# A change to a kernel

A Trainium2 kernel in raw Bass. Each change is traced through the code before it is run; then its result is given, and at the end why.

## The inputs

From the reference program:

~~~python
D_MODEL = 1024
BATCH = 1
SEQ = 1024
DEPTH = 1
DEC_BATCH = 8
DEC_SEQ = 4
PAST_LEN = 8192
PAGE_SIZE = 128
N_BRANCH = 4
BRANCH_W = D_MODEL // 2
CONV_A_W = 3
A_GROUPS = 8
RET_HEADS = 4
RET_DK = BRANCH_W // RET_HEADS
RET_DV = BRANCH_W // RET_HEADS
ROPE_BASE = 10000.0
CONV_C_W = 31
C_GROUPS = 8
ML_HEADS = 4
ML_DK = BRANCH_W // ML_HEADS
CHUNK = 128
EPS = 1e-6
N_IN = 16 * BRANCH_W + 2 * ML_HEADS + N_BRANCH * D_MODEL
kernel_name = "hybrid_gated_parallel_conv_retnet_conformer_mlstm_step"
_drawn_inputs = setup_inputs
def setup_inputs(seed: int = 0) -> dict:
    key = jax.random.key(seed)
    ks = jax.random.split(key, 24)
    W = BRANCH_W
    f32 = jnp.float32
    def nrm(k, shape, s):
        return jax.random.normal(k, shape, f32) * s
    return {
        "x_prompt": nrm(ks[0], (BATCH, SEQ, D_MODEL), 1.0),
        "x_sample": nrm(ks[1], (DEC_BATCH, DEC_SEQ, D_MODEL), 1.0),
        "state_conv_a": nrm(ks[2], (DEPTH, DEC_BATCH, CONV_A_W - 1, W), 1.0),
        "state_ret": nrm(ks[3], (DEPTH, DEC_BATCH, RET_HEADS, RET_DK, RET_DV), 0.1),
        "state_conv_c": nrm(ks[4], (DEPTH, DEC_BATCH, CONV_C_W - 1, W), 1.0),
        "state_mlstm_C": nrm(ks[5], (DEPTH, DEC_BATCH, ML_HEADS, ML_DK, ML_DK), 0.1),
        "state_mlstm_n": nrm(ks[6], (DEPTH, DEC_BATCH, ML_HEADS, ML_DK), 0.1),
        "state_mlstm_m": nrm(ks[7], (DEPTH, DEC_BATCH, ML_HEADS), 1.0),
        "norm_g": 1.0 + nrm(ks[8], (DEPTH, D_MODEL), 0.05),
        "w_in": nrm(ks[9], (DEPTH, D_MODEL, N_IN), D_MODEL ** -0.5),
        "conv_a_w": nrm(ks[10], (DEPTH, CONV_A_W, W), CONV_A_W ** -0.5),
        "conv_c_w": nrm(ks[11], (DEPTH, CONV_C_W, W), CONV_C_W ** -0.5),
        "conv_c_b": nrm(ks[12], (DEPTH, W), 0.02),
        "ln_c_g": 1.0 + nrm(ks[13], (DEPTH, W), 0.05),
        "ln_c_b": nrm(ks[14], (DEPTH, W), 0.02),
        "ret_gn_g": 1.0 + nrm(ks[15], (DEPTH, W), 0.05),
        "ml_gn_g": 1.0 + nrm(ks[16], (DEPTH, W), 0.05),
        "ml_gate_b": jnp.concatenate([nrm(ks[17], (DEPTH, ML_HEADS), 0.1),
                                      jnp.linspace(3.0, 6.0, ML_HEADS, dtype=f32)[None, :]
                                      + nrm(ks[18], (DEPTH, ML_HEADS), 0.1)], axis=-1),
        "w_br": nrm(ks[19], (DEPTH, N_BRANCH, W, D_MODEL), W ** -0.5),
        "w_out": nrm(ks[20], (DEPTH, D_MODEL, D_MODEL), D_MODEL ** -0.5),
        "final_g": 1.0 + nrm(ks[21], (D_MODEL,), 0.05),
    }
def setup_inputs(seed=0):
    import zlib
    import numpy as np
    out = dict(_drawn_inputs(seed))
    spreads = {}
    factors = {'conv_c_b': 8.0, 'ln_c_g': 5.531, 'ln_c_b': 32.543, 'ret_gn_g': 4.073, 'ml_gn_g': 3.991}
    for name, (base, spread) in spreads.items():
        noise = np.random.default_rng([zlib.crc32(name.encode()), seed]).standard_normal(out[name].shape)
        drawn = base * np.exp(spread * noise) if base else spread * noise
        out[name] = __import__('jax').numpy.asarray(drawn.astype(out[name].dtype))
    for name, factor in factors.items():
        out[name] = (out[name] * factor).astype(out[name].dtype)
    return out
~~~

## The kernel

This version passes the check below. Parts that the changes do not touch are left out, as marked.

~~~python
from contextlib import ExitStack
import concourse.bass as bass
from concourse import mybir
F32 = mybir.dt.float32
F32R = mybir.dt.float32r
ALU = mybir.AluOpType
ACT = mybir.ActivationFunctionType
P = 128
D = 1024
KD = D // P
TP, NB, TS = 1024, 8, 4
NS = NB * TS
T = TP + NS
BLK = T // 3
SBK = T // 4
W = 512
HEADS = 4
CH = TP // P
# ... lines 19 to 21 left out
EXTW = TP + CW - 1 + NB * (TS + CW - 1)
CUEW = TP + AW - 1 + NB * (TS + AW - 1)
RING = 2
BANKS = 6
KP = 3
PARTS = (slice(0, 3), slice(3, 6), slice(6, 8))
# ... lines 28 to 34 stand in the diff
C_ID = 0
C_INT, C_WS, C_INTS, C_WSS, C_DEC, C_DECS, C_BM = 128, 132, 136, 140, 144, 148, 152
C1 = 160
C_TRI, C_MSK, C_TRIS, C_MSKS = 0, 128, 256, 288
C2 = 320
def make_plan():
    units, plan = [], []
    def phase(group, tasks):
        first, at = len(units), 0
        units.extend(group)
        blocks = [(u, b) for u in range(first, len(units)) for b in range(3)]
# ... lines 46 to 61 left out
    def attention(hd):
        t = [[("a", hd, 0)]]
        t += [[("b", hd, c - 1), ("a", hd, c)] for c in range(1, CH)]
        t += [[("b", hd, CH - 1), ("as", hd)], [("bs1", hd), ("pn", hd)], [("bs2", hd)],
              [("pr", hd)], [], [("pt", hd, 0)], [("pt", hd, 1)]]
        return t
# ... lines 68 to 72 left out
        return [("rq", cols(2048, h), h + 4), ("rk", cols(2560, h), h + 4), ("rv", cols(3072, h), h + 4)]
    def z(hd):
        return [("z", cols(7680, hd) if hd < 4 else cols(3584, hd - 4), hd)]
# ... lines 76 to 85 stand in the diff
            phase(mlstm(1), spread(attention(0), 1, 1.55))
        else:
            phase(late(mlstm(h), z(h - 1)), spread(attention(h - 1), 0, 2.05))
    for h in range(4):
        steps = attention(h + 3)
        tasks = spread(steps[:6], 0, 2)
        for x, step in zip((12, 13, 14, 15, 17, 18, 19, 22, 23), steps[6:]):
            tasks.setdefault(x, []).extend(step)
        if h:
            for i, x in enumerate((3, 7, 11, 13, 16, 19)):
                tasks.setdefault(x, []).append(("comb", h - 1, i))
            for c in range(3):
# ... lines 98 to 111 stand in the diff
    pairs = []
    rest = iter(gate_units[PLAIN_GATES:])
    def gate_pair():
        a, b = next(rest), next(rest)
        return ("g", (a, b), (("wg", a), ("wg", b)))
    def glu(g):
        return ("cvcg", g, (cols(4096, g), cols(4608, g)))
    def conv_a(g):
        return ("acau", g, (cols(512, g), cols(1024, g)))
    def out_a(g):
        return ("abaz", g, (cols(0, g), cols(1536, g)))
    def out_c(g):
        return ("cz", g, (cols(5120, g), cols(5120, g + 1)))
    late_tasks = {0: [("hist", 1), ("ahist",)], 1: [("t4", k) for k in range(4)]}
# ... lines 126 to 132 stand in the diff
        at = 14 * len(pairs)
        if kind[0] == "cvcg":
            tasks_at(at + 16, ("ext_out", kind[1]))
# ... lines 136 to 142 left out
        before = pairs[-1][0] if pairs else None
        free = {"cvcg": (0, 1, 2, 5, 6, 9, 10), "acau": (0, 1, 2, 5, 6, 9, 10), "abaz": (0, 1, 2, 5, 6)}.get(
            kind[0], (2, 6, 10, 11, 12, 13) if before == "acau" else (0, 1, 2, 5, 6, 9, 10, 11, 12, 13))
# ... lines 146 to 149 left out
    nw = len(pairs)
    first_pair = {("cvcg", g): w for w, (kind, g, _) in enumerate(pairs) if kind == "cvcg"}
    spots = [(w, s) for w, slots in enumerate(room) for s in slots]
    for g in range(4):
        for i in range(1, CW):
# ... lines 155 to 157 left out
            tasks_at(s, *([("tap0", g)] if i == 1 else []), ("tap", g, i))
            if i == 8:
                tasks_at(spots.pop(0)[1], ("tap_s", g))
# ... lines 161 to 174 stand in the diff
    spl, loads, users = [], [], {}
    order = iter([("win", w, i) for w in range(nw) for i in range(7)])
    queue = []
    ready = {0: None, 1: None, 2: None}
    def push_loads():
        while queue and queue[0][1] in ready:
            src, slot = queue.pop(0)
            plan_out.append(("load", len(loads), ready.pop(slot)))
            loads.append((src, slot))
            at_load[src] = len(loads) - 1
    def emit_split(item):
        plan_out.append(("split", len(spl)))
        at_split[item] = len(spl)
        spl.append(item)
        if item[0] == "win":
            if item[2] in (4, 5):
                ready[loads[at_load[("win", item[1], item[2] - 4)]][1]] = len(spl) - 1
        else:
            ready[loads[at_load[item]][1]] = len(spl) - 1
        push_loads()
    plan_out, at_load, at_split = [], {}, {}
    for n in range(n1):
        queue.append((("plain", n), n % 2))
    cyc = [n1 % 2, (n1 + 1) % 2, 2]
    for q in range(2 * nw):
# ... lines 200 to 207 stand in the diff
        if s[0] != "unit_end":
            plan_out.append(s)
            continue
# ... lines 211 to 226 stand in the diff
        slot_of[tile] = cycle[t % 6]
        prev[tile] = tiles[t - 6] if t >= 6 else None
    outs = [(n, j) for n in ORDER for j in range(KD)]
    final = {slot_of[t]: t for t in tiles[-6:]}
    pcyc = sorted(range(4), key=lambda s: tiles.index(final[s]))
# ... lines 232 to 235 left out
    for i, m in ((0, 12), (1, 13), (2, 14), (3, 21), (4, 22)):
        sequence.insert(sequence.index(("p", m)) + 1, ("keep", i))
# ... lines 238 to 251 left out
    at = 0
# ... lines 253 to 299 left out
def place(u, b):
    return 2 * b + u if u < 2 else 3 * u + b
# ... lines 302 to 362 left out
        for which, tp in EATS[kind].get((s[2], s[3]), ()):
# ... lines 364 to 369 left out
def gate_stores():
    use, pieces, by_sig = [0] * NT, {}, {}
    for (w, which, tp), idx in sorted(SIG.items(), key=lambda x: x[1]):
        kind, units, _ = PAIRS[w]
        if kind == "g":
            unit, blk = units[which // 20], 2 * tp + (which % 10 - 1)
# ... lines 376 to 396 left out
def hybrid_step(nc, xT, xtok, ngain, wa, wg, wi, wb, wo, vec, fg, gbias, c1, c2, decay, rot, ah, chist, m0, st,
                y, sa_p, sa_s, sc_p, sc_s, o_p, o_s, om_p, om_s):
    ctx = ExitStack()
    with ctx:
        base = -(-nc.sbuf_base // 32) * 32
        spot = [base]
        def at(name, shape, dt, offset):
            return nc.alloc_sbuf_tensor_at(name, shape, dt, offset=offset)
# ... lines 405 to 411 left out
        def sem(name):
            return ctx.enter_context(nc.semaphore(name))
        h_at = spot[0]
        h_hi = sb("h_hi", [P, KD, T], F32R)
        h_lo = sb("h_lo", [P, KD, T], F32R)
        acc_at = spot[0]
        acc = sb("acc", [P, KD, T])
# ... lines 419 to 437 left out
        eps = sb("eps", [P, 1])
        ng = sb("ng", [P, KD])
        ss = sb("ss", [P, 9, 2])
# ... lines 441 to 479 left out
        so = sb("so", [P, CH + 1, P])
# ... lines 481 to 541 left out
        wx_lo = [at(f"wx_lo{i}", [P, D], F32R, a + 4 * D) for i, a in enumerate(wx_at)]
        spot[0] = o_at
        xr = [sb(f"xr{i}", [P, D]) for i in range(2)]
        yt = [sb(f"yt{i}", [P, D]) for i in range(2)]
        yo = [sb(f"yo{i}", [P, D]) for i in range(2)]
        fgb = sb("fgb", [P, D])
        squares = sb("squares", [P, D])
        assert spot[0] <= o_at + 8 * HEADS * T
        assert max(att_end, set_at + 32 * D) <= nc.sbuf_usable_end, (att_end, x_at)
        bank = [ctx.enter_context(nc.psum_tensor(f"bank{i}", [P, 512], F32)) for i in range(BANKS)]
        sums_ps = ctx.enter_context(nc.psum_tensor("sums_ps", [P, 1024], F32))
# ... lines 553 to 558 stand in the diff
        xt_in = [sem(f"xt_in{i}") for i in range(6)]
        const_in = sem("const_in")
        w_in = [sem(f"w_in{i}") for i in range(3)]
# ... lines 562 to 585 left out
        freed = {"A": sem("freed_by_act"), "V": sem("freed_by_dve")}
# ... lines 587 to 591 left out
        total = sem("total")
# ... lines 593 to 596 left out
        sel_ready = sem("sel_ready")
# ... lines 598 to 607 left out
        gate_pe = sem("gate_pe")
        gate_dve = sem("gate_dve")
        gate_act = sem("gate_act")
# ... lines 611 to 646 left out
        xr_in = [sem(f"xr_in{i}") for i in range(2)]
        fin_hi = sem("fin_hi")
        fin_lo = sem("fin_lo")
        y_pe = sem("y_pe")
        y_sum = sem("y_sum")
        y_sq = sem("y_sq")
        y_act = sem("y_act")
        y_rec = sem("y_rec")
# ... lines 655 to 657 left out
        y_out = [sem(f"y_out{i}") for i in range(2)]
# ... lines 659 to 663 left out
        def seg(c):
            return slice(c * P, c * P + P) if c < CH else slice(TP, T)
# ... lines 666 to 708 left out
        def split_src(item):
# ... lines 710 to 716 left out
            first, second = stage_of(("win", w, 0)), stage_of(("win", w, 1))
# ... lines 718 to 723 left out
        def walk(handlers):
            for step in PLAN:
                if step[0] in handlers:
                    handlers[step[0]](*step[1:])
# ... lines 728 to 742 left out
            def wait(self):
                self.eng.wait_ge(self.s, self.n)
        @block.sync
        def _(sp):
            def load(q, after):
                item, slot = LOADS[q]
                ap = load_of(item)
                if after is not None:
                    sp.wait_ge(lo_done, after + 1)
                sp.dma_start(stage[slot][:, 0:ap.shape[-1]], ap).then_inc(w_in[slot], 16)
            for i in range(6):
                b, k0 = i // 2, 4 * (i % 2)
                sp.dma_start(xt[:, b, k0:k0 + 4, :], xT[b, :, k0:k0 + 4, :]).then_inc(xt_in[i], 16)
                if i == 1:
                    sp.dma_start(ng[:, :], ngain).then_inc(ng_in, 16)
                    sp.dma_start(cst[:, :], c1).then_inc(ident_in, 16)
                    load(0, None)
                    load(1, None)
# ... lines 761 to 770 stand in the diff
                    sp.wait_ge(freed["A"], FREED[("blk", u, b)][1])
                    sp.dma_start(g_rows[UNITS[u][2], :, tok(b)], gp[x % 2][:, :]).then_inc(gp_out[x % 2], 16)
            def prod(w, i, tp):
                if PAIRS[w][0] == "g" and signed("g", i):
                    idx = SIG[(w, SIG_AT[i], tp)]
                    unit, blk_, _ = GATE_OF[idx]
                    sp.wait_ge(sgt_ready, idx + 1)
                    sp.dma_start(g_rows[unit, :, sub(blk_)], sgt[idx % NT][:, :]).then_inc(g_out[idx % NT], 16)
            def oload(n, k):
                if n == 0 and k == 0:
                    sp.wait_ge(o_out, 16 * 16)
                    for s in ext_out:
                        sp.wait_ge(s, 64)
                    sp.wait_ge(misc_out, 64)
                if n and k == 0:
                    sp.wait_ge(blk_done, ALL_PRODUCTS)
                sp.dma_start(o_raw[n][:, k, :], o_rows[4 * ORDER[n] + k]).then_inc(o_in[k], 16)
            def gload(x):
# ... lines 789 to 791 left out
                if unit in PLAIN_GATE:
                    if b == 0:
                        for i in range(2):
                            sp.wait_ge(gp_out[i], 16 * (3 * PLAIN_GATES // 2))
                elif b == 0:
                    for slot, use in GATE_PIECES[unit]:
                        sp.wait_ge(g_out[slot], 16 * use)
                if x == 3:
                    sp.wait_ge(sgt_ready, len(SIG))
                if x == 48:
                    sp.wait_ge(blk_done, DONE[("pblk", 7, 2)])
                if piece_use(x) > 1:
                    sp.wait_ge(piece_used, x - (6 if x < 48 else 5) + 1)
                sp.dma_start(piece[piece_slot(x)][:, :], g_rows[unit, :, tok(b)]).then_inc(piece_in[piece_slot(x)], 16)
            walk({"load": load, "blk": blk, "prod": prod, "oload": oload, "gload": gload})
# ... lines 807 to 816 stand in the diff
                for _ in range(n):
                    pe.matmul(bank[4][:, 0:P], ones[:, :], ones[:, :], start=True, stop=True)
            def square_sums(b):
                pe.wait_ge(total, b + 1)
                for j in range(4):
                    mm = pe.matmul(tb[0:CK, 4 * b + j:4 * b + j + 1], sq[b % 2][:, 0, CK * j:CK * j + CK], ones[:, 0:1],
                                   start=True, stop=True)
                mm.then_inc(ss_done, 1)
            def spread_row(b):
                if b == 0:
                    pe.wait_ge(ident_in, 16)
                pe.wait_ge(recip_done, b + 1)
                for j in range(4):
                    mm = pe.matmul(rows[b][:, CK * j:CK * j + CK], rcol[:, 4 * b + j:4 * b + j + 1].to_broadcast([CK, P]),
# ... lines 831 to 842 stand in the diff
                    pe.wait_ge(*last[n_bank])
            def blk(u, b, half):
# ... lines 845 to 852 stand in the diff
                take(n % BANKS)
# ... lines 854 to 861 stand in the diff
                    if k in (0, 3, 6):
                        pe.wait_ge(hl_dve, 3 * b + k // 3 + 1)
                    pe.matmul(out, if_tile[:, k, :], h_hi[:, k, tok(b)], start=(k == 0), stop=False)
                    mm = pe.matmul(out, if_tile[:, k, :], h_lo[:, k, tok(b)], start=False, stop=(k == KD - 1))
                if half:
                    mm.then_inc(blk_done, 1)
            def blk_half(u, b, half):
# ... lines 869 to 872 left out
                for k in range(4 * half, 4 * half + 4):
                    hi = w_hi[u % RING][:, k * P:(k + 1) * P]
                    lo = w_lo[u % RING][:, k * P:(k + 1) * P]
# ... lines 876 to 878 left out
                    mm = pe.matmul(out, lo, h_hi[:, k, tok(b)], start=False, stop=(k == KD - 1))
                if half:
                    mm.then_inc(blk_done, 1)
            def prod(w, i, tp):
                kind, n = PAIRS[w][0], 2 * w + tp + 1
                tile = ("win", w, i)
# ... lines 885 to 917 left out
                first = i in (P1, P6, P5)
                for k in range(4):
                    hi, lo = hi_t[:, k * P:(k + 1) * P], lo_t[:, k * P:(k + 1) * P]
                    pe.matmul(out, hi, a_hi(k), start=(first and k == 0), stop=False, skip_group_check=True)
                    pe.matmul(out, hi, a_lo(k), start=False, stop=False, skip_group_check=True)
                    mm = pe.matmul(out, lo, a_hi(k), start=False, stop=(k == 3), skip_group_check=True)
                mm.then_inc(blk_done, 1)
            def pblk(m, b):
                n, nb = m // KD, (3 * m + b) % BANKS
                tile = ("p", m)
                if b == 0:
                    pe.wait_ge(lo_done, AT_SPLIT[tile] + 1)
                    if m % KD == 0:
                        pe.wait_ge(olo_done, 4 * n + 4)
                take(nb)
                e, c = FREED[("pblk", m, b)]
                last[nb] = (freed[e], c)
                out, hi_t, lo_t = bank[nb][:, 0:BLK], t_hi[SLOT_OF[tile]], t_lo[SLOT_OF[tile]]
                for k in range(4):
                    hi, lo = hi_t[:, k * P:(k + 1) * P], lo_t[:, k * P:(k + 1) * P]
                    pe.matmul(out, hi, o_hi[n][:, k, tok(b)], start=(k == 0), stop=False)
# ... lines 939 to 951 stand in the diff
                pe.matmul(tb[0:NS, 160:164], cst2[0:NS, C_TRIS:C_TRIS + NS], lf[0:NS, 32:36], start=True,
                          stop=True).then_inc(gate_pe, 1)
            def m4():
                pe.wait_ge(gate_dve, 4)
                pe.transpose(pb[0:32, 0:P], aa[:, 0:32], ident)
                pe.transpose(pb[0:32, P:2 * P], ff[:, 0:32], ident)
                pe.transpose(pb[0:4, 256:288], aa[0:NS, 32:36], ident[0:NS, 0:NS])
                pe.transpose(pb[0:4, 288:320], ff[0:NS, 32:36], ident[0:NS, 0:NS]).then_inc(gate_pe, 1)
            def m5():
                pe.wait_ge(gate_dve, 5)
                pe.matmul(tb[0:1, 0:32], cm[1][:, P - 1:P], ident[0:32, 0:32], start=True, stop=True)
                pe.matmul(tb[0:1, 32:64], ft[:, P - 1:P], ident[0:32, 0:32], start=True, stop=True).then_inc(gate_pe, 1)
            def m6():
# ... lines 965 to 968 left out
                for h in range(HEADS):
                    mm = pe.matmul(tb[:, 192 + 8 * h:200 + 8 * h], ident[0:4, h:h + 1].to_broadcast([4, P]), dms[:, :],
                                   start=True, stop=True)
                mm.then_inc(gate_pe, 1)
            def m7():
                pe.wait_ge(gate_dve, 7)
                pe.transpose(pb[:, 0:32], nm[:, :], ident[0:32, 0:32])
                for i in range(3):
                    mm = pe.transpose(pb[0:NS, 32 + 4 * i:36 + 4 * i], rs[:, i, :], ident[0:4, 0:4])
                mm.then_inc(gate_pe, 1)
            def mws():
                pe.wait_ge(gate_dve, 8)
                for h in range(HEADS):
                    mm = pe.matmul(pb[0:NS, h * NS:(h + 1) * NS], ident[0:4, h:h + 1].to_broadcast([4, NS]), rs[:, 0, :],
# ... lines 983 to 1034 left out
            def state_half(hd, half):
                e = width(hd)
                for i in range(4):
                    out = tb[:, 129 * i:129 * i + e] if i < 3 else pb[:, 258:258 + e]
                    mm = pe.matmul(out, kx[:, 4 * half + i, :], v1s[:, 0:e], start=True, stop=True)
                mm.then_inc(upd_ready, 1)
# ... lines 1041 to 1043 left out
            def pt(hd, half):
                pe.wait_ge(norm_done, hd + 1)
                if half == 0:
                    pe.wait_ge(upd_done, 2 * hd + 2)
                    for g, t in ((0, tb), (1, pb)):
                        for c in range(4):
                            mm = pe.transpose(t[:, c * P:(c + 1) * P], rt[:, 4 * g + c, 0:P], ident)
                        mm.then_inc(pt_ready, 1)
                else:
                    pe.wait_ge(pt_used, 3 * hd + 1)
                    pe.transpose(tb[:, 0:NS], rt[0:NS, CH, 0:P], ident[0:NS, 0:NS]).then_inc(pt_ready, 1)
            def lnm(b):
                pe.wait_ge(pt_used, 24)
                pe.wait_ge(ln_dve, 4 * b + 1)
                pe.matmul(tb[:, 0:BLK], ones[:, :], lnsq[:, 0, :], start=True, stop=True).then_inc(ln_pe, 1)
# ... lines 1059 to 1070 stand in the diff
                    take(2 * i + 1)
                if i >= 4:
                    pe.wait_ge(y_sum, 2 * (i - 3))
                for q in range(2):
                    out = ring[2 * (i % 4) + q][:, :]
                    for k in range(KD):
                        if i == 0 and q == 1 and k == 2:
                            pe.wait_ge(lo_done, NSPL)
                        t, cols = 4 * q + k // 2, slice(512 * (k % 2), 512 * (k % 2) + 512)
                        if t < 6:
# ... lines 1081 to 1086 stand in the diff
                    mm.then_inc(y_pe, 1)
        @block.scalar
        def _(act):
            own = Chain(act, act_step)
            def split(s):
                item = SPL[s]
                kind = item[0]
                if kind == "win":
                    w, i = item[1:]
                    if i in (P1, P2):
                        loaded(act, ("win", w, 0))
                    elif i == P4:
                        loaded(act, ("win", w, 1))
                    else:
                        act.wait_ge(wsum_done, 4 * w + {P5: 1, P6: 2, P7: 3, P3: 4}[i])
                else:
                    loaded(act, item)
                if kind == "plain" and item[1] >= RING:
                    act.wait_ge(blk_done, DONE[("blk", item[1] - RING, 2)])
                elif kind != "plain" and PREV[item] is None:
                    if SLOT_OF[item] >= 4:
                        act.wait_ge(upd_done, 16)
                    else:
                        act.wait_ge(blk_done, DONE[("blk", NU - 2 + (SLOT_OF[item] // 2 + NU) % 2, 2)])
                elif kind != "plain":
                    prev = PREV[item]
                    act.wait_ge(blk_done, DONE[("prod",) + prev[1:] + (1,)] if prev[0] == "win" else DONE[("pblk", prev[1], 2)])
                if item in (("keep", 3), ("keep", 4)):
                    act.wait_ge(piece_used, 48)
                if item == ("keep", 5):
                    act.wait_ge(acc_final, 1)
                act.activation(dst_of(item)[0], split_src(item), ACT.Copy).then_inc(hi_done, 1)
            def square(i):
# ... lines 1120 to 1123 left out
                act.activation(sq[b % 2][:, k0:k0 + 4, :], xt[:, b, k0:k0 + 4, :], ACT.Square).then_inc(sq_done, 1)
            def root(b):
                act.wait_ge(ss_done, b + 1)
                act.activation(rcol[:, 4 * b:4 * b + 4], tb[0:CK, 4 * b:4 * b + 4], ACT.Sqrt, scale=0.5,
                               bias=eps[0:CK, :]).then_inc(sqrt_done, 1)
            def upper(b, i):
                act.wait_ge(hn_dve, 3 * b + i + 1)
                ks = PARTS[i]
                act.activation(h_hi[:, ks, tok(b)], xt[:, b, ks, :], ACT.Copy).then_inc(hh_done, 1)
            act.wait_ge(ones_set, 4)
            own(act.activation(ss[:, 0, 1:2], eps[:, :], ACT.Sqrt))
# ... lines 1135 to 1144 stand in the diff
            square(4)
            root(1)
            square(5)
# ... lines 1148 to 1158 left out
            def blk(u, b):
                kind, _, info = UNITS[u]
                n = place(u, b)
                ps = bank[n % BANKS][:, 0:BLK]
# ... lines 1163 to 1165 left out
                if kind == "if":
# ... lines 1167 to 1170 left out
                    act.activation(gif[IFW - IFC:IFW, tok(b)], ps[IFW - IFC:IFW, :], ACT.Copy).then_inc(freed["A"], 1)
                elif kind in ("mq", "mo", "rv"):
                    hd = info
                    dst = {"mq": qkv[hd % 2][:, 0], "mo": ob[hd % 2][:, :], "rv": qkv[hd % 2][:, 2]}[kind]
                    act.activation(dst[:, tok(b)], ps, ACT.Copy).then_inc(freed["A"], 1)
                    if kind in ("mo", "rv") and b == 2:
                        act.wait_ge(freed["A"], FREED[("blk", u, b)][1])
                        act.sem_inc(qkv_act, 1)
                elif kind == "z":
                    if b == 0 and 3 <= info < 7:
                        act.wait_ge(qkv_dve, info + 2)
                    sigmoid_to_sg(u, b, ps)
                elif kind == "cv":
                    act.activation(cb[:, tok(b)], ps, ACT.Copy).then_inc(freed["A"], 1)
                elif kind == "cg":
                    sigmoid_to_sg(u, b, ps)
                    act.wait_ge(sg_ready, SGN[(u, b)] + 1)
                    act.sem_inc(freed["A"], 1)
                elif kind == "g":
                    m = GN[(u, b)]
# ... lines 1191 to 1199 stand in the diff
                own.wait()
                act.activation(ef[:, :], ef[:, :], ACT.Ln, bias=1.0).then_inc(gate_act, 1)
            def m7():
                act.wait_ge(gate_dve, 8)
                act.activation(ex[:, :, :], ex[:, :, :], ACT.Exp).then_inc(gate_act, 1)
                act.activation(decs[:, :, :], decs[:, :, :], ACT.Exp).then_inc(gate_act, 1)
            def mw(c):
                act.wait_ge(gate_dve, 9 + c)
                act.activation(wt[:, c, :, :], wt[:, c, :, :], ACT.Exp).then_inc(gate_act, 1)
            def mws():
                act.wait_ge(gate_dve, 17)
                act.activation(wts[:, :, :], wts[:, :, :], ACT.Exp).then_inc(gate_act, 1)
            def a(hd, c):
# ... lines 1213 to 1219 left out
                else:
                    act.wait_ge(gate_act, 13)
# ... lines 1222 to 1264 left out
            def prod(w, i, tp):
# ... lines 1266 to 1306 left out
            def osplit(n, k):
                act.wait_ge(o_in[k], 16 * (n + 1))
                act.activation(o_hi[n][:, k, :], o_raw[n][:, k, :], ACT.Copy).then_inc(ohi_done, 1)
            def tap0(g):
# ... lines 1311 to 1319 left out
                act.activation(conv_ps, ext[g % 2][:, 0:TP], ACT.Identity, scale=vc[:, g, V_CW:V_CW + 1],
                               bias=vc[:, g, V_CB:V_CB + 1]).then_inc(tap0_done, 1)
# ... lines 1322 to 1327 left out
            def lns(b):
                act.wait_ge(ln_pe, 2 * b + 2)
                act.activation(pb[:, 0:BLK], pb[:, 0:BLK], ACT.Sqrt, bias=eps[:, :]).then_inc(ln_act, 1)
            def ln3a(g):
                act.wait_ge(ln_dve, 12 + g)
                act.activation(sl[:, :], cc[g][:, :], ACT.Sigmoid, scale=vc[:, g, V_LG:V_LG + 1],
                               bias=vc[:, g, V_LB:V_LB + 1]).then_inc(ln_act, 1)
            def blk_end(u, b, half):
                if half:
                    blk(u, b)
            def fin_first(part):
                act.wait_ge(blk_done, DONE[("pblk", BRANCH_LAST[2], 2)])
# ... lines 1340 to 1353 stand in the diff
                    fin(i + 2)
# ... lines 1355 to 1366 stand in the diff
        def _(pool):
            def sums(w, pair):
                first, second = stage_of(("win", w, 0)), stage_of(("win", w, 1))
                if pair == 0:
                    if w == 0:
                        pool.wait_ge(upd_done, 16)
                    loaded(pool, ("win", w, 1))
                    pool.tensor_tensor(wsum[0][:, :], second[:, 0:W], second[:, W:D], ALU.add).then_inc(wsum_done, 1)
                    loaded(pool, ("win", w, 0))
                    pool.wait_ge(wsum_done, 4 * w + 1)
                    pool.tensor_tensor(wsum[1][:, :], wsum[0][:, :], first[:, 0:W], ALU.subtract).then_inc(wsum_done, 1)
                else:
                    pool.tensor_tensor(second[:, 0:W], first[:, 0:W], second[:, 0:W], ALU.subtract).then_inc(wsum_done, 1)
                    pool.wait_ge(wsum_done, 4 * w + 2)
                    pool.tensor_tensor(wsum[1][:, :], first[:, W:D], wsum[1][:, :], ALU.subtract).then_inc(wsum_done, 1)
            def split(s):
                item = SPL[s]
                if item[0] == "win" and item[2] == P1:
                    sums(item[1], 0)
                hi, lo = dst_of(item)
                pool.wait_ge(hi_done, s + 1)
                pool.tensor_tensor(lo, split_src(item), hi.bitcast(F32), ALU.subtract).then_inc(lo_done, 1)
                if item[0] == "win" and item[2] == P5:
                    sums(item[1], 1)
            pool.memset(ones[:, :], 1.0 / W).then_inc(ones_set, 1)
            pool.memset(eps[:, :], EPS).then_inc(ones_set, 1)
            pool.memset(if_tile.bitcast(F32), 0.0).then_inc(ones_set, 1)
            pool.memset(gif[:, :], 0.0).then_inc(ones_set, 1)
            def total_of(b):
                q, n = sq[b % 2], 4 * (b - 1)
                for i in range(2):
                    h = q[:, 4 * i:4 * i + 4, :]
                    pool.wait_ge(sq_done, 2 * b + i + 1)
                    pool.tensor_tensor(h[:, 0:2, :], h[:, 0:2, :], h[:, 2:4, :], ALU.add).then_inc(pool_step, 1)
                    pool.wait_ge(pool_step, n + 2 * i + 1)
# ... lines 1402 to 1410 stand in the diff
                pool.wait_ge(upd_done, 2 * hd + 2)
                pool.dma_start(o_s[hd], smp[:, :, :]).then_inc(smp_out, 16)
                pool.wait_ge(cn_final, 2 * hd + 2)
# ... lines 1414 to 1426 left out
            def comb_split(k, c):
                pool.wait_ge(comb_hi, 3 * k + c + 1)
                pool.tensor_tensor(c_lo[c][:, k, :, :], c_raw[c][:, k, :, :], c_hi[c][:, k, :, :].bitcast(F32),
                                   ALU.subtract).then_inc(comb_lo, 1)
            def t4(k):
                pool.wait_ge(t4_hi, k + 1)
                pool.tensor_tensor(h4(h_lo, k, 1), pairs2(t4f[k][:, :]), h4(h_hi, k, 1).bitcast(F32), ALU.subtract).then_inc(t4_lo, 1)
            def osplit(n, k):
                pool.wait_ge(ohi_done, 4 * n + k + 1)
                pool.tensor_tensor(o_lo[n][:, k, :], o_raw[n][:, k, :], o_hi[n][:, k, :].bitcast(F32),
                                   ALU.subtract).then_inc(olo_done, 1)
            def state_out(g):
# ... lines 1439 to 1441 left out
                pool.dma_start(sc_p[:, g], e[:, TP:TP + CW - 1]).then_inc(ext_out[g % 2], 16)
# ... lines 1443 to 1462 left out
            def blk(u, b, half):
# ... lines 1464 to 1473 left out
            def m7():
# ... lines 1475 to 1477 left out
            def m6():
# ... lines 1479 to 1491 left out
        def _(dve):
# ... lines 1493 to 1500 left out
            def reciprocal(b):
                dve.wait_ge(sqrt_done, b + 1)
                dve.reciprocal(rcol[:, 4 * b:4 * b + 4], rcol[:, 4 * b:4 * b + 4]).then_inc(recip_done, 1)
# ... lines 1504 to 1554 left out
            def blk(u, b, half):
# ... lines 1556 to 1559 left out
                ps = bank[n % BANKS][:, 0:BLK]
# ... lines 1561 to 1618 left out
            def prod(w, i, tp):
# ... lines 1620 to 1735 left out
            def gated_part(w, which, tp):
                kind, info, _ = PAIRS[w]
                ps = bank[{11: 0, 21: 2, 12: 4}[which] + tp][:, 0:SBK]
# ... lines 1739 to 1766 left out
            def comb4(k):
# ... lines 1768 to 1779 left out
            def pblk(m, b):
                x = 3 * m + b
                n, j = m // KD, OUTS[m][1]
                ps, gate = bank[x % BANKS][:, 0:BLK], piece[piece_slot(x)][:, :]
# ... lines 1784 to 1797 left out
            def m1():
                dve.wait_ge(gate_pe, 1)
                own(dve.tensor_copy(gg[:, 0:CH, :], tb[:, 0:64].rearrange("p (c g) -> p c g", g=8)))
                own(dve.tensor_copy(gg[0:NS, CH, :], tb[0:NS, 64:72]))
                own.wait()
                dve.sem_inc(gate_dve, 1)
# ... lines 1804 to 1807 left out
            def m2():
# ... lines 1809 to 1816 left out
            def m3():
# ... lines 1818 to 1824 left out
            def m4():
# ... lines 1826 to 1857 left out
            def m5():
# ... lines 1859 to 1868 left out
            def m6():
# ... lines 1870 to 1877 left out
            def m7():
# ... lines 1879 to 1893 left out
            def mw(c):
# ... lines 1895 to 1903 left out
            def mws():
# ... lines 1905 to 2089 left out
            def as_(hd):
                a(hd, CH)
            def fin_first(part):
# ... lines 2093 to 2106 stand in the diff
            for i in range(9):
                if i + 2 < 9:
                    fin(i + 2)
                dve.wait_ge(xr_in[i % 2], 16 * (i // 2 + 1))
                if i >= 2:
# ... lines 2112 to 2125 stand in the diff
    log_g = np.log1p(-(2.0 ** (-5.0 - np.arange(HEADS))))
    t = np.arange(P)
    ts = np.arange(NS) % TS
# ... lines 2129 to 2214 left out
~~~

## The check

Each version is built for the chip and then run in the instruction-level simulator with its race detector on. The run must end, and the outputs must be finite and agree with the reference within bounds. A version can fail by a data race, a semaphore race, a deadlock, NaN or inf, wrong values, a read of memory that it has not written, or a refusal by the build. The simulator fills memory that was never written with NaN and refuses most reads of bytes that still belong to an earlier tile. The race detector takes semaphore waits and drains, with what follows from them, as order. Queue order serves between TensorE's matmuls and transposes, except in the row-tile case below; on another engine it does not order a compute instruction's write after an earlier compute instruction's read, whatever the distance. It also counts as data races, when nothing orders them, two engines on one PSUM bank and 32-partition quadrant, reads included; two matmuls from different row tiles of one tiling mode into one bank and quadrant; and two Pool instructions in which different Q7 cores both read or both write the same 16 partitions, the cores being counted from each operand's start partition. A wait on an engine's compute instruction covers its earlier compute instructions. Most reads of SBUF or PSUM bytes last written under another tensor's name are refused, padding included.

## Change 1, to the kernel above

~~~diff
--- before.py
+++ after.py
@@ -28,7 +28,7 @@
 CK = BLK // 4
 IFC, IFW = 8, 40
 ORDER = (1, 3, 0, 2)
-PLAIN_GATES = 4
+PLAIN_GATES = 2
 NT = 4
 V_CW, V_AW, V_CB, V_LG, V_LB, V_RG, V_MG = 0, 31, 34, 35, 36, 37, 38
 NV = 39
@@ -76,10 +76,11 @@
     def late(group, late_unit):
         return group[:2] + late_unit + group[2:]
     gate_units = [n * KD + j for n in ORDER for j in range(KD)]
-    gates = {10: [("m1",)], 11: [("m2",)], 14: [("m3",)], 15: [("m4",)], 19: [("m5",)], 22: [("m6",)], 24: [("m7",)]}
+    gates = {10: [("m0", 0)], 11: [("m0", 3)], 12: [("m0", 6), ("m1",)], 13: [("m2",)], 16: [("m3",)], 17: [("m4",)], 21: [("m5",)],
+             24: [("m6",)], 26: [("m7",)]}
     for c in range(0, CH, 2):
-        gates[28 + c // 2] = [("mw", c), ("mw", c + 1)]
-    gates[32] = [("mws",)]
+        gates[30 + c // 2] = [("mw", c), ("mw", c + 1)]
+    gates[34] = [("mws",)]
     phase([("if", ("wi", 0), 0)] + mlstm(0)[:2] + z(0) + mlstm(0)[2:], gates)
     for h in range(1, 4):
         if h == 1:
@@ -98,14 +99,14 @@
                 tasks.setdefault((20, 22, 23)[c], []).append(("comb_split", h - 1, c))
         phase(late(ret(h), z(h + 3)), tasks)
     tasks = {}
-    for x, step in zip((0, 1, 2, 4, 5, 6, 8, 9, 11, 13, 15, 17, 18, 20, 21), attention(7)):
+    for x, step in zip((0, 1, 2, 4, 5, 6, 8, 9, 11, 13, 15, 16, 17, 18, 19), attention(7)):
         tasks.setdefault(x, []).extend(step)
     for i in range(6):
         tasks.setdefault(2 * i + 1, []).append(("comb", 3, i))
     for c in range(3):
         tasks.setdefault(14 + 2 * c, []).append(("comb_split", 3, c))
     for k in range(4):
-        tasks.setdefault(24 + 3 * k, []).append(("comb4", k))
+        tasks.setdefault((20, 22, 24, 26)[k], []).append(("comb4", k))
     glu0 = [("cv", cols(4096, 0), 0), ("cg", cols(4608, 0), 0)]
     phase(late(glu0, z(7)) + [("g", ("wg", n), n) for n in gate_units[:PLAIN_GATES]], tasks)
     n1 = len(units)
@@ -126,7 +127,7 @@
     def tasks_at(at, *steps):
         late_tasks.setdefault(at, []).extend(steps)
     room = []
-    for what in (glu(1), None, conv_a(0), None, out_a(0), None, glu(2), None, conv_a(1), None, glu(3), None, out_a(1),
+    for what in (None, glu(1), None, conv_a(0), None, out_a(0), None, glu(2), None, conv_a(1), None, glu(3), None, out_a(1),
                  conv_a(2), None, out_a(2), None, conv_a(3), None, out_a(3), None, None, None, out_c(0), out_c(2),
                  None, None):
         kind = what or gate_pair()
@@ -161,14 +162,14 @@
                 spots.pop(0)
         if g < 2:
             tasks_at(s + 3, ("hist", g + 2))
-    at = s + 1
+    at = max(s + 1, 14 * pairs.index(conv_a(3)) + 26)
     for b in range(3):
         for late_by, step in ((0, "ln0"), (5, "lnm"), (6, "ln1"), (9, "ln1b"), (12, "lnv"), (13, "lns"), (15, "ln2")):
             tasks_at(at + 16 * b + late_by, (step, b))
     for g in range(4):
         tasks_at(at + 48 + 4 * g, ("ln3a", g))
         tasks_at(at + 50 + 4 * g, ("ln3", g))
-    assert at + 50 + 12 <= 14 * 23 + 8, at
+    assert at + 50 + 12 <= 14 * 24 + 8, at
     for k in range(4):
         tasks_at(14 * (nw - 2) + 3, ("oload", 0, k))
         tasks_at(14 * (nw - 2) + 9 + 3 * k, ("osplit", 0, k))
@@ -200,8 +201,8 @@
         queue.append((("win", q // 2, q % 2), cyc[q % 3]))
     first = plan
     push_loads()
+    emit_split(("plain", 0))
     emit_split(("plain", 1))
-    emit_split(("plain", 0))
     start_steps = plan_out
     plan_out = []
     for s in first:
@@ -211,16 +212,11 @@
         u = s[1]
         if u + RING < n1:
             emit_split(("plain", u + RING))
-        if u == n1 - 3:
-            emit_split(("win", 0, 0))
-        if u == n1 - 2:
-            emit_split(("win", 0, 1))
-            emit_split(("win", 0, 2))
-        if u == n1 - 1:
-            for i in range(3, 6):
+        if u >= n1 - 3:
+            for i in range(2 * (u - n1 + 3), 2 * (u - n1 + 4)):
                 emit_split(("win", 0, i))
     r1, r0 = (n1 - 1) % RING, (n1 - 2) % RING
-    cycle = [4, 2 * r0, 2 * r0 + 1, 2 * r1, 2 * r1 + 1, 5]
+    cycle = [4, 5, 2 * r0, 2 * r0 + 1, 2 * r1, 2 * r1 + 1]
     slot_of, prev = {}, {}
     tiles = [("win", w, i) for w in range(nw) for i in range(7)]
     for t, tile in enumerate(tiles):
@@ -553,6 +549,8 @@
         tb, pb = sums_ps[:, 0:512], sums_ps[:, 512:1024]
         conv_ps = sums_ps[:, 0:TP]
         ident = cst[:, C_ID:C_ID + P]
+        h_both = at("h_both", [P, 2, KD, T], F32R, h_at)
+        by_turn = (CH,) + tuple(range(CH))
         g_rows = nc.dram_tensor("g_rows", [4 * KD, P, T], F32, kind="Internal").ap()
         o_rows = nc.dram_tensor("o_rows", [16, P, T], F32, kind="Internal").ap()
         nm_row = nc.dram_tensor("nm_row", [CH * HEADS, P], F32, kind="Internal").ap()
@@ -761,10 +759,10 @@
             sp.dma_start(vc[:, :, :], vec).then_inc(const_in, 16)
             sp.dma_start(m0t[:, :], m0).then_inc(const_in, 16)
             sp.dma_start(gb[:, :], gbias).then_inc(const_in, 16)
-            load(2, 1)
+            load(2, 0)
             sp.wait_ge(row_ready, 3)
             sp.dma_start(cst2[:, :], c2).then_inc(late_in, 16)
-            load(3, 0)
+            load(3, 1)
             def blk(u, b, half):
                 if half and UNITS[u][0] == "g":
                     x = GN[(u, b)]
@@ -807,10 +805,10 @@
             sp.wait_ge(blk_done, len(DONE))
             sp.dma_start(fgb[:, :], fg.partition_broadcast(P)).then_inc(late_in, 16)
             for i in range(9):
-                r0 = i * P if i < 8 else T - P
+                r0, n = by_turn[i] * P, (P if i else NS)
                 if i >= 2:
                     sp.wait_ge(y_sum, 2 * (i - 1))
-                sp.dma_start(xr[i % 2][:, :], xtok[r0:r0 + P, :]).then_inc(xr_in[i % 2], 16)
+                sp.dma_start(xr[i % 2][0:n, :], xtok[r0:r0 + n, :]).then_inc(xr_in[i % 2], 16)
         @block.tensor
         def _(pe):
             def keep_busy(n):
@@ -831,12 +829,11 @@
                                    ident[0:CK, 0:CK], start=True, stop=True)
                 mm.then_inc(row_ready, 1)
             pe.wait_ge(ones_set, 1)
-            keep_busy(20)
+            keep_busy(28)
             square_sums(0)
             keep_busy(3)
             spread_row(0)
-            keep_busy(14)
-            square_sums(1)
+            keep_busy(22)
             last = {}
             def take(n_bank):
                 if n_bank in last:
@@ -845,8 +842,8 @@
                 n = place(u, b)
                 if half:
                     blk_half(u, b, 1)
-                    if n == 1:
-                        square_sums(2)
+                    if u == 0 and b < 2:
+                        spread_row(b + 1)
                     return
                 if b == 0:
                     pe.wait_ge(lo_done, AT_SPLIT[("plain", u)] + 1)
@@ -854,8 +851,8 @@
                 e, c = FREED[("blk", u, b)]
                 last[n % BANKS] = (freed[e], c)
                 blk_half(u, b, 0)
-                if u == 0 and b < 2:
-                    spread_row(b + 1)
+                if n < 3 and u + b < 2:
+                    square_sums(n + 1)
             def if_half(b, half):
                 out = bank[place(0, b) % BANKS][0:IFW, 0:BLK]
                 for k in range(4 * half, 4 * half + 4):
@@ -939,13 +936,15 @@
                     pe.matmul(out, hi, o_lo[n][:, k, tok(b)], start=False, stop=False)
                     mm = pe.matmul(out, lo, o_hi[n][:, k, tok(b)], start=False, stop=(k == 3))
                 mm.then_inc(blk_done, 1)
-            def m1():
-                pe.wait_ge(gate_act, 1)
-                pe.wait_ge(sel_ready, 1)
-                for c in range(CH + 1):
+            def m0(first):
+                if first == 0:
+                    pe.wait_ge(gate_act, 1)
+                    pe.wait_ge(sel_ready, 1)
+                for c in range(first, first + 3):
                     r = P if c < CH else NS
                     mm = pe.matmul(tb[0:r, 8 * c:8 * c + 8], gif[:, seg(c)], sel[:, :], start=True, stop=True)
-                mm.then_inc(gate_pe, 1)
+                if c == CH:
+                    mm.then_inc(gate_pe, 1)
             def m3():
                 pe.wait_ge(gate_dve, 3)
                 pe.matmul(tb[:, 128:160], cst2[:, C_TRI:C_TRI + P], lf[:, 0:32], start=True, stop=True)
@@ -1059,12 +1058,12 @@
             def lnv(b):
                 pe.wait_ge(ln_dve, 4 * b + 3)
                 pe.matmul(pb[:, 0:BLK], ones[:, :], lnsq[:, 0, :], start=True, stop=True).then_inc(ln_pe, 1)
-            walk({"blk": blk, "prod": prod, "pblk": pblk, "m1": m1, "m3": m3, "m4": m4, "m5": m5, "m6": m6, "m7": m7, "mws": mws,
+            walk({"blk": blk, "prod": prod, "pblk": pblk, "m0": m0, "m3": m3, "m4": m4, "m5": m5, "m6": m6, "m7": m7, "mws": mws,
                   "a": a, "b": b, "as": as_, "bs1": bs1, "bs2": bs2, "pt": pt, "lnm": lnm, "lnv": lnv})
             ring = bank + [tb, pb]
             pe.wait_ge(lo_done, NSPL - 3)
             for i in range(9):
-                s = seg(i) if i < 8 else slice(T - P, T)
+                s = seg(by_turn[i])
                 pe.wait_ge(fin_lo, i + 3)
                 if i < 3:
                     take(2 * i)
@@ -1081,6 +1080,10 @@
                             hi, lo = wx_hi[t][:, cols], wx_lo[t][:, cols]
                         else:
                             hi, lo = w_hi[LAST_RING[t - 6]][:, cols], w_lo[LAST_RING[t - 6]][:, cols]
+                        if i == 0:
+                            pe.matmul(out[0:2 * NS, :], h_both[:, :, k, s], hi, start=(k == 0), stop=False)
+                            mm = pe.matmul(out[0:2 * NS, :], h_both[:, :, k, s], lo, start=False, stop=(k == KD - 1))
+                            continue
                         pe.matmul(out, h_hi[:, k, s], hi, start=(k == 0), stop=False)
                         pe.matmul(out, h_hi[:, k, s], lo, start=False, stop=False)
                         mm = pe.matmul(out, h_lo[:, k, s], hi, start=False, stop=(k == KD - 1))
@@ -1135,10 +1138,10 @@
             square(0)
             square(1)
             split(0)
+            split(1)
             root(0)
             square(2)
             square(3)
-            split(1)
             upper(0, 0)
             upper(0, 1)
             upper(0, 2)
@@ -1191,9 +1194,10 @@
                     if m >= 2:
                         act.wait_ge(gp_out[m % 2], 16 * (m // 2))
                     act.activation(gp[m % 2][:, :], ps, ACT.Sigmoid).then_inc(freed["A"], 1)
-            def m1():
-                act.wait_ge(freed["A"], place(0, 2) + 1)
-                act.sem_inc(gate_act, 1)
+            def m0(first):
+                if first == 0:
+                    act.wait_ge(freed["A"], place(0, 2) + 1)
+                    act.sem_inc(gate_act, 1)
             def m2():
                 act.wait_ge(gate_dve, 2)
                 own(act.activation(ef[:, :], lf[:, :], ACT.Exp, scale=-1.0))
@@ -1340,14 +1344,14 @@
                 act.wait_ge(acc_done, 21 + part)
                 for i in range(2):
                     ks = slice(7 * part, 7 + part)
-                    act.activation(h_hi[:, ks, seg(i)], acc[:, ks, seg(i)], ACT.Copy).then_inc(fin_hi, 1)
+                    act.activation(h_hi[:, ks, seg(by_turn[i])], acc[:, ks, seg(by_turn[i])], ACT.Copy).then_inc(fin_hi, 1)
             walk({"fin": fin_first, "blk": blk_end, "split": split, "prod": prod, "comb_split": comb_split, "t4": t4, "osplit": osplit,
-                  "m1": m1, "m2": m2, "m7": m7, "mw": mw,
+                  "m0": m0, "m2": m2, "m7": m7, "mw": mw,
                   "mws": mws, "a": a, "b": b, "as": as_, "bs1": bs1, "pr": pr, "tap0": tap0,
                   "ln1": ln1, "lns": lns, "ln3a": ln3a})
             act.wait_ge(acc_final, 1)
             def fin(i):
-                s = seg(i)
+                s = seg(by_turn[i])
                 act.activation(h_hi[:, :, s], acc[:, :, s], ACT.Copy).then_inc(fin_hi, 1)
             for i in range(9):
                 if i + 2 < 9:
@@ -1355,12 +1359,12 @@
                 act.wait_ge(y_sum, 2 * i + 2)
                 if i:
                     act.wait_ge(y_sq, i)
-                act.activation(squares[:, :], yt[i % 2][:, :], ACT.Square, accum_out=ss[:, i, 0:1]).then_inc(y_sq, 1)
+                r0, n = by_turn[i] * P, (P if i else NS)
+                act.activation(squares[0:n, :], yt[i % 2][0:n, :], ACT.Square, accum_out=ss[0:n, i, 0:1]).then_inc(y_sq, 1)
                 act.wait_ge(y_sq, i + 1)
-                act.activation(ss[:, i, 1:2], ss[:, i, 0:1], ACT.Sqrt, scale=1.0 / D, bias=eps[:, :]).then_inc(y_act, 1)
-                r0, p0 = (i * P, 0) if i < 8 else (TP, P - NS)
+                act.activation(ss[0:n, i, 1:2], ss[0:n, i, 0:1], ACT.Sqrt, scale=1.0 / D, bias=eps[0:n, :]).then_inc(y_act, 1)
                 act.wait_ge(y_done, i + 1)
-                act.dma_start(y[r0:r0 + (P if i < 8 else NS), :], yo[i % 2][p0:P, :]).then_inc(y_out[i % 2], 16)
+                act.dma_start(y[r0:r0 + n, :], yo[i % 2][0:n, :]).then_inc(y_out[i % 2], 16)
             act.wait_ge(y_out[0], 16 * 5)
             act.wait_ge(y_out[1], 16 * 4)
         @block.gpsimd
@@ -1402,9 +1406,10 @@
                     pool.tensor_tensor(h[:, 0, :], h[:, 0, :], h[:, 1, :], ALU.add).then_inc(pool_step, 1)
                 pool.wait_ge(pool_step, n + 4)
                 pool.tensor_tensor(q[:, 0, :], q[:, 0, :], q[:, 4, :], ALU.add).then_inc(total, 1)
+            pool.wait_ge(total, 1)
             split(0)
+            split(1)
             total_of(1)
-            split(1)
             total_of(2)
             pool.dma_start(smp[:, :, :], st[0]).then_inc(smp_in, 16)
             def upd(hd):
@@ -2093,14 +2098,15 @@
                 for i in range(2):
                     ks = slice(7 * part, 7 + part)
                     dve.wait_ge(fin_hi, 2 * part + i + 1)
-                    TT(h_lo[:, ks, seg(i)], acc[:, ks, seg(i)], h_hi[:, ks, seg(i)].bitcast(F32), ALU.subtract).then_inc(fin_lo, 1)
+                    s = seg(by_turn[i])
+                    TT(h_lo[:, ks, s], acc[:, ks, s], h_hi[:, ks, s].bitcast(F32), ALU.subtract).then_inc(fin_lo, 1)
             walk({"fin": fin_first, "blk": blk, "prod": prod, "pblk": pblk, "comb": comb, "comb4": comb4, "tap_a": tap_a, "tap_s": tap_s, "m1": m1, "m2": m2, "m3": m3, "m4": m4, "m5": m5, "m6": m6, "m7": m7, "mw": mw, "mws": mws,
                   "a": a, "b": b, "as": as_, "bs1": bs1, "bs2": bs2, "pn": pn, "pr": pr, "pt": pt, "tap": tap,
                   "ln0": ln0, "ln1": ln1, "ln1b": ln1b, "ln2": ln2, "ln3": ln3})
             own.wait()
             dve.sem_inc(acc_final, 1)
             def fin(i):
-                s = seg(i)
+                s = seg(by_turn[i])
                 dve.wait_ge(fin_hi, i + 3)
                 TT(h_lo[:, :, s], acc[:, :, s], h_hi[:, :, s].bitcast(F32), ALU.subtract).then_inc(fin_lo, 1)
             dve.wait_ge(late_in, 32)
@@ -2112,14 +2118,21 @@
                     dve.wait_ge(y_sq, i - 1)
                 for q in range(2):
                     dve.wait_ge(y_pe, 2 * i + q + 1)
-                    s = slice(512 * q, 512 * q + 512)
-                    TT(yt[i % 2][:, s], (bank + [tb, pb])[2 * (i % 4) + q][:, :], xr[i % 2][:, s], ALU.add).then_inc(y_sum, 1)
+                    s, ps = slice(512 * q, 512 * q + 512), (bank + [tb, pb])[2 * (i % 4) + q]
+                    if i == 0:
+                        own(dve.tensor_copy(yo[0][0:NS, s], ps[NS:2 * NS, :]))
+                        own(TT(xr[0][0:NS, s], ps[0:NS, :], xr[0][0:NS, s], ALU.add))
+                        own.wait()
+                        TT(yt[0][0:NS, s], yo[0][0:NS, s], xr[0][0:NS, s], ALU.add).then_inc(y_sum, 1)
+                        continue
+                    TT(yt[i % 2][:, s], ps[:, :], xr[i % 2][:, s], ALU.add).then_inc(y_sum, 1)
+                n = P if i else NS
                 dve.wait_ge(y_act, i + 1)
-                dve.reciprocal(ss[:, i, 1:2], ss[:, i, 1:2]).then_inc(y_rec, 1)
+                dve.reciprocal(ss[0:n, i, 1:2], ss[0:n, i, 1:2]).then_inc(y_rec, 1)
                 dve.wait_ge(y_rec, i + 1)
                 if i >= 2:
                     dve.wait_ge(y_out[i % 2], 16 * (i // 2))
-                dve.scalar_tensor_tensor(yo[i % 2][:, :], yt[i % 2][:, :], ss[:, i, 1:2], fgb[:, :], ALU.mult,
+                dve.scalar_tensor_tensor(yo[i % 2][0:n, :], yt[i % 2][0:n, :], ss[0:n, i, 1:2], fgb[0:n, :], ALU.mult,
                                          ALU.mult).then_inc(y_done, 1)
 def _constants(np):
     f = np.float32
~~~

### Trace

1. The hunks, in order.
   - `PLAIN_GATES` 4 to 2, which makes n1 two units shorter and adds a gate pair.
   - `gates` gains `m0` at 10, 11 and 12, and later steps move by about two. `attention(7)` and `comb4` steps get earlier slots.
   - The tuple that `for what in` walks gains a leading None. The `at` of the layer norm becomes a max, and its assert bound goes to 14*24+8.
   - The first two splits swap order, `("win", 0, i)` splits are spread two per unit, and in the `cycle` list 5 moves from the end to second place.
   - New name `h_both` [P, 2, KD, T] at `h_at`, and `by_turn` = (8, 0..7).
   - SP: `load(2, 0)`, `load(3, 1)`, and `xr` loads in the new order with n rows.
   - PE: `keep_busy` counts; `square_sums(1)` moves inside `blk`, where `spread_row(b + 1)` moves to the second half; `m1` becomes `m0`; the final projection uses `by_turn` and `h_both` at i == 0.
   - ACT: `split(1)` earlier, `m0`, and the final parts by n rows.
   - Pool: a wait on `total` >= 1, and `split(1)` before `total_of(1)`.
   - DVE: `by_turn`, a new i == 0 sum, and n-row operands.

2. Plain splits and loads. `emit_split(("plain", 0))` now comes first, so split 0 frees slot 0 and load 2 waits `lo_done` >= 1; split 1 frees slot 1 and load 3 waits `lo_done` >= 2. SP's `load(2, 0)` and `load(3, 1)` encode exactly that. ACT runs `split(0)`, `split(1)`, `root(0)`; the splits need only `w_in`, so they do not depend on the root. Pool runs `split(0)`, `split(1)` after `total` >= 1. Could that wait form a cycle? `total_of(1)` and `total_of(2)` are Pool's own and sum b = 1 and b = 2; the first `total` increment, for b = 0, comes from neither call. The first one belongs to a left-out line, and the passing PE already needed it for `square_sums(0)`. No cycle shows.

3. Window splits. With u = n1-3, n1-2 and n1-1, the range gives i = 0,1, then 2,3, then 4,5. The reordered cycle gives i = 0 slot 4, i = 1 slot 5, i = 2,3 the ring r0 freed by unit n1-2, and i = 4,5 the ring r1 freed by n1-1. ACT's wait for a tile with no predecessor takes `NU - 2 + (SLOT // 2 + NU) % 2`, which keys on the slot's ring parity, so it names the right unit. Slots 4 and 5 wait `upd_done` >= 16. The order matches the ring's release.

4. The start of PE. `square_sums(0)` waits `total` >= 1, and `spread_row(0)` waits `recip_done` >= 1. Then `square_sums(1)` no longer stands before the walk. It is replaced by this line at the end of the first half of a block:
   `if n < 3 and u + b < 2: square_sums(n + 1)`.
   Which blocks meet it? `place(u, b)` returns `2 * b + u` for u < 2 and `3 * u + b` otherwise.
   - (u, b) = (0, 0): n = 0, sum 0, so `square_sums(1)`, wait `total` >= 2.
   - (1, 0): n = 1, sum 1, so `square_sums(2)`, wait `total` >= 3.
   - (0, 1): n = 2, 2 < 3 and 0 + 1 < 2, so `square_sums(3)`, wait `total` >= 4.
   - (1, 1): n = 3, excluded. For u = 2, n = 6, excluded.
   So three calls arise where the three blocks of tokens b = 0, 1, 2 need only two after `square_sums(0)`.

5. Is there a fourth increment of `total`? `total_of(b)` ends with one `.then_inc(total, 1)`, called for b = 1 and b = 2. The first comes from elsewhere for b = 0. `square_sums(b)` waits `b + 1`, which is sound only if each b gives one increment; a larger first increment would let b = 1 or 2 pass before its sum. T // 3 = 352 and `xT` is loaded as three blocks over `i // 2` for i in range(6), so no fourth block of squares exists. ACT calls `square(4)` and `square(5)` last, for b = 2. The line for b = 0 is left out, but the passing waits rest on a total of 3. The value stops at 3.

6. Does anything skip the call? `blk` returns early only in its `half` branch; unit 0's block 1 has a first half. The old code placed `spread_row` at this same point for u == 0, b < 2, so the point is reached. The operands of `square_sums(3)` are legal: `sq[1]` and `tb[0:88, 12:16]`, so the build has nothing to refuse. PE's instruction stream stops at `wait_ge(total, 4)`. Behind it stands the second half of block (0, 1), whose `blk_done` never comes, and `split` of unit 2 waits for `DONE[("blk", 0, 2)]`. Nothing on another engine raises `total`. The Trainium skill, in its page on debugging hangs, names exactly such an unsatisfiable semaphore wait as a usual kernel-level hang.

7. `m0`. Three calls with first = 0, 3, 6 write `tb[:, 8c:8c+8]` for c = 0..8; only the call with c == 8 increments `gate_pe`. DVE's `m1` waits `gate_pe` >= 1 before reading columns 0 to 72. ACT signals `gate_act` once, in `m0(0)`, after its own `freed["A"]` wait, so the root reads of `tb` are over. That part holds.

8. The final projection. At i == 0 PE reads `h_both[:, :, k, s]`, 2 × 32 columns, into 64 partitions. `h_hi` is 8*1056*4 = 33792 bytes and a multiple of 32, so the geometry fits `h_lo` behind it. Who wrote the bytes under the name `h_both`? Nobody: ACT writes `h_hi` and DVE writes `h_lo`. The check refuses most reads of bytes last written under another name, so this too would likely fail, but only at the tail, long after PE's early stop.

9. DVE's new sum at i == 0. `ps[NS:2*NS]` and `ps[0:NS]` are read separately, each with one PSUM input, and `own.wait()` precedes the combining add. The `y_out` wait is not needed for the first use of `yo[0]`. These close, given the `Chain` helper whose body is partly left out.

10. Weighing. The wait for a fourth `total` is met on every schedule during the first few projection blocks, ahead of the aliased `h_both` read at the very end. The run is expected to stop with PE waiting on `total` >= 4, which has only three increments.

Verdict before the run: it deadlocks (chance of passing: 3 in 100).

### Result

The version was refused by the build.

~~~text
AssertionError: matmul: the stationary operand (lhsT) lowers to [[16896, 128], [8448, 2], [1, 32]], which must be a [K, M] pattern with exactly one free dimension (got 3 dims including the partition dim); slice or rearrange lhsT so its free dims merge (the compiler back end: "RHS AP can only have one free dimension")
  line 2213, in kernel: hybrid_step(nc, **args)
  line 812, in hybrid_step: @block.tensor
  line 1084, in _: pe.matmul(out[0:2 * NS, :], h_both[:, :, k, s], hi, start=(k == 0), stop=False)
~~~

## Trying a fix

The message refuses the stationary operand `h_both[:, :, k, s]`: it lowers to [16896, 128], [8448, 2], [1, 32]. 8448 is KD * T, the distance from `h_hi` to `h_lo`, so 2 and 32 cannot merge into one free dimension of 64. The line `h_both = at(...)` set this off; steps 8 and 10 saw only its naming fault. A repair can give 2 * NS adjacent columns per k, written under the name PE reads. Columns 960 to 1024 of `h_hi` serve: turn 8 alone overwrites them, after ACT has waited for `y_sum` >= 12. Both naming and shape are cured, and two matmuls per k stay. The fault of steps 4 to 6 is mended too: block (0, 1) has n = 2 and calls `square_sums(3)`; `n < 2` leaves the two calls needed.

~~~diff
--- before.py
+++ after.py
@@ -550,5 +550,5 @@
         conv_ps = sums_ps[:, 0:TP]
         ident = cst[:, C_ID:C_ID + P]
-        h_both = at("h_both", [P, 2, KD, T], F32R, h_at)
+        few_hi, few_lo, few_both = slice(TP - 2 * NS, TP - NS), slice(TP - NS, TP), slice(TP - 2 * NS, TP)
         by_turn = (CH,) + tuple(range(CH))
         g_rows = nc.dram_tensor("g_rows", [4 * KD, P, T], F32, kind="Internal").ap()
@@ -852,5 +852,5 @@
                 last[n % BANKS] = (freed[e], c)
                 blk_half(u, b, 0)
-                if n < 3 and u + b < 2:
+                if n < 2:
                     square_sums(n + 1)
             def if_half(b, half):
@@ -1082,6 +1082,6 @@
                             hi, lo = w_hi[LAST_RING[t - 6]][:, cols], w_lo[LAST_RING[t - 6]][:, cols]
                         if i == 0:
-                            pe.matmul(out[0:2 * NS, :], h_both[:, :, k, s], hi, start=(k == 0), stop=False)
-                            mm = pe.matmul(out[0:2 * NS, :], h_both[:, :, k, s], lo, start=False, stop=(k == KD - 1))
+                            pe.matmul(out[0:2 * NS, :], h_hi[:, k, few_both], hi, start=(k == 0), stop=False)
+                            mm = pe.matmul(out[0:2 * NS, :], h_hi[:, k, few_both], lo, start=False, stop=(k == KD - 1))
                             continue
                         pe.matmul(out, h_hi[:, k, s], hi, start=(k == 0), stop=False)
@@ -1345,5 +1345,6 @@
                 for i in range(2):
                     ks = slice(7 * part, 7 + part)
-                    act.activation(h_hi[:, ks, seg(by_turn[i])], acc[:, ks, seg(by_turn[i])], ACT.Copy).then_inc(fin_hi, 1)
+                    s = seg(by_turn[i])
+                    act.activation(h_hi[:, ks, s if i else few_hi], acc[:, ks, s], ACT.Copy).then_inc(fin_hi, 1)
             walk({"fin": fin_first, "blk": blk_end, "split": split, "prod": prod, "comb_split": comb_split, "t4": t4, "osplit": osplit,
                   "m0": m0, "m2": m2, "m7": m7, "mw": mw,
@@ -2100,5 +2101,7 @@
                     dve.wait_ge(fin_hi, 2 * part + i + 1)
                     s = seg(by_turn[i])
-                    TT(h_lo[:, ks, s], acc[:, ks, s], h_hi[:, ks, s].bitcast(F32), ALU.subtract).then_inc(fin_lo, 1)
+                    hi = h_hi[:, ks, s if i else few_hi]
+                    lo = h_lo[:, ks, s] if i else h_hi[:, ks, few_lo]
+                    TT(lo, acc[:, ks, s], hi.bitcast(F32), ALU.subtract).then_inc(fin_lo, 1)
             walk({"fin": fin_first, "blk": blk, "prod": prod, "pblk": pblk, "comb": comb, "comb4": comb4, "tap_a": tap_a, "tap_s": tap_s, "m1": m1, "m2": m2, "m3": m3, "m4": m4, "m5": m5, "m6": m6, "m7": m7, "mw": mw, "mws": mws,
                   "a": a, "b": b, "as": as_, "bs1": bs1, "bs2": bs2, "pn": pn, "pr": pr, "pt": pt, "tap": tap,
~~~

The stationary slice is now 64 adjacent columns of one tensor, and `fin_lo` >= 3 covers both halves for all k. `total` is awaited up to 3 only. The new risk is an earlier tenant of columns 960 to 1024 in left-out lines, though the wait in `fin_first` likely frees the whole region. The engines after PE had not been built when the message came, so a second fault may show. On balance a pass is likelier than not. Chance of passing: 73 in 100.

The patched version gave wrong values.

~~~text
output 0 (1, 1024, 1024): relative error 4.842e-06 (under 2e-2 is asked for); farthest at (0, 724, 865): 2.660942554473877 for 2.6609816551208496
output 1 (8, 4, 1024): relative error 1.869e-01 (under 2e-2 is asked for); farthest at (2, 3, 1005): 1.0032994747161865 for 0.2050684243440628
output 2 (1, 1, 2, 512): relative error 7.963e-07 (under 2e-2 is asked for); farthest at (0, 0, 1, 438): 3.099378824234009 for 3.0993740558624268
output 3 (1, 8, 2, 512): relative error 5.881e-06 (under 2e-2 is asked for); farthest at (0, 6, 0, 167): 4.560105323791504 for 4.560163974761963
output 4 (1, 1, 4, 128, 128): relative error 3.957e-06 (under 2e-2 is asked for); farthest at (0, 0, 3, 39, 124): 5.205079078674316 for 5.205108642578125
output 5 (1, 8, 4, 128, 128): relative error 4.844e-06 (under 2e-2 is asked for); farthest at (0, 6, 0, 24, 115): -0.909956693649292 for -0.909968912601471
[cut]
~~~

### A second try, on top of the first

Build refusal and stop are gone; the run ends, with output 1, the sample rows, at relative error 1.869e-01 while output 0 holds. Another fault of the change, which the refusal hid, now shows. `fin_first(1)` copies `acc` for k = 7 at `acc_done` >= 22. Likely that counts the last branch's 24 blocks: 21 completes k 0 to 6, and 22 adds only block 0 of k = 7. That sufficed for segments 0 and 1; `by_turn[0]` = 8 puts columns 1024 to 1055 there, in block 2. One branch of four missing in one k of eight gives about sqrt(1/32) = 0.18, near the report. DVE awaits `fin_hi` inside its walk, likely before that block, so a higher count could deadlock. The k = 7 copy of turn 0 has to follow `acc_final` instead, as increment 4.

~~~diff
--- before.py
+++ after.py
@@ -1065,5 +1065,5 @@
             for i in range(9):
                 s = seg(by_turn[i])
-                pe.wait_ge(fin_lo, i + 3)
+                pe.wait_ge(fin_lo, max(i + 3, 4))
                 if i < 3:
                     take(2 * i)
@@ -1343,5 +1343,5 @@
                 act.wait_ge(blk_done, DONE[("pblk", BRANCH_LAST[2], 2)])
                 act.wait_ge(acc_done, 21 + part)
-                for i in range(2):
+                for i in range(part, 2):
                     ks = slice(7 * part, 7 + part)
                     s = seg(by_turn[i])
@@ -1352,4 +1352,5 @@
                   "ln1": ln1, "lns": lns, "ln3a": ln3a})
             act.wait_ge(acc_final, 1)
+            act.activation(h_hi[:, 7:8, few_hi], acc[:, 7:8, seg(CH)], ACT.Copy).then_inc(fin_hi, 1)
             def fin(i):
                 s = seg(by_turn[i])
@@ -2097,7 +2098,7 @@
                 a(hd, CH)
             def fin_first(part):
-                for i in range(2):
+                for i in range(part, 2):
                     ks = slice(7 * part, 7 + part)
-                    dve.wait_ge(fin_hi, 2 * part + i + 1)
+                    dve.wait_ge(fin_hi, part + i + 1)
                     s = seg(by_turn[i])
                     hi = h_hi[:, ks, s if i else few_hi]
@@ -2109,4 +2110,6 @@
             own.wait()
             dve.sem_inc(acc_final, 1)
+            dve.wait_ge(fin_hi, 4)
+            TT(h_hi[:, 7:8, few_lo], acc[:, 7:8, seg(CH)], h_hi[:, 7:8, few_hi].bitcast(F32), ALU.subtract).then_inc(fin_lo, 1)
             def fin(i):
                 s = seg(by_turn[i])
~~~

Turn 0 now reads k = 7 of `acc` only after DVE's last sum, and PE starts it at `fin_lo` >= 4. Both counters still reach 4 before `fin(2)`, so every later wait keeps its number. DVE raises `acc_final` before it awaits increment 4, so no cycle arises. What remains open is the reading of `acc_done` and the place of the `fin` steps, both in left-out lines; the size of the error supports them. Chance of passing: 91 in 100.

The patched version passed the check.

The run confirms the three repairs together, in the simulator and not on a chip; none was tested alone. The patch cures the faults and keeps two matmuls per k and the new turn order. It gives up the early copy of k = 7 for turn 0, which now follows `acc_final`. What `acc_done` counts, and where the `fin` steps stand, remain guesses at left-out lines. The first forecast's "`fin_lo` >= 3 covers both halves for all k" was false in effect: the k = 7 values were incomplete. The estimate sqrt(1/32) is weak support for those guesses: it leaves out the input rows `xr` that are added before the norm, and the message does not print how the relative error is formed.

## Why change 1 failed

The deciding rule comes from the message: a stationary operand has exactly one free dimension. Two strips of adjacent columns merge into one only where the outer step equals the length of the inner strip, here 32. Before the change each matmul took one strip, `h_hi[:, k, s]` or `h_lo[:, k, s]`, so the rule was met. The build traces this line, so the refusal precedes any run.

The second fault has its own rule: a count awaited before a copy must cover the last sum into the columns that are copied. The early turns used to be segments 0 and 1, columns 0 to 255, which lie inside block 0 of 352 columns. Turn 0 now takes columns 1024 to 1055, inside block 2, while the waits in `fin_first` stayed as they were. The run reported wrong values and no race. That fits a copy that is ordered, but ordered before the last sum, likely by DVE's own wait on `fin_hi`.

On a chip. The build refuses this version, so no program exists and nothing reaches a chip.

The trace in hindsight. Step 8 went wrong. It wrote "2 × 32 columns, into 64 partitions" of `h_both[:, :, k, s]` and checked size and alignment, but never worked out the steps of the operand. The ranking in step 10 then weighed only faults of a run, though a build refusal comes before them wherever its line stands in the kernel.

No step set the new order of `by_turn` against the `acc_done` waits in `fin_first`, which the diff leaves unchanged. The first run showed that fault in output 1.

Step 4's count is right: `if n < 3 and u + b < 2` also admits u = 0, b = 1 at n = 2, hence `square_sums(3)`. The patched version has `if n < 2:` and passes. The hang itself was never run, as the refusal came first. Step 8's other suspicion, bytes written as `h_hi` and `h_lo` but read as `h_both`, was not run either; the patched version writes and reads them as `h_hi`. Step 6's "Nothing on another engine raises `total`" is false: Pool waits for `total` >= 1 before its own first increment, and the patched version passes, so another engine makes the first increment in a left-out line. Step 6's remark that the build has nothing to refuse holds at most for the operands of `square_sums(3)`.

To carry over. When a change packs two strips of a tensor into one stationary matmul operand, write out the step and count of each free dimension after integer indexing and check that they merge into one. Do this before tracing semaphores, because a refused operand stops the build wherever it stands in the kernel. When a change reorders the pieces of a tail, check each unchanged count against the piece that it now guards.
